# A change to a kernel

A Trainium2 kernel in Tile for eight cores. Each change is traced through the code before it is run; then its result is given, and at the end why.

## The inputs

From the reference program:

~~~python
D_MODEL = 1024
BATCH = 1
SEQ = 256
DEPTH = 2
GRID_W = 64
CTX_LEN = 256
N_HEADS = 8
N_KV_HEADS = 2
HEAD_DIM = 64
GROUP = N_HEADS // N_KV_HEADS
WINDOW = 128
BLOCK = 128
ROPE_BASE = 10000.0
ROPE_FREQS = HEAD_DIM // 4
CONF_W = 256
CONF_K = 31
SC_W = 256
SC_K = 3
FN_W = 256
FN_GROUPS = 4
FN_GROUP_W = FN_W // FN_GROUPS
N_BRANCH = 4
Q_W = N_HEADS * HEAD_DIM
KV_W = N_KV_HEADS * HEAD_DIM
IN_SIZES = (Q_W, KV_W, KV_W, 2 * CONF_W, SC_W, SC_W, SC_W, FN_W, N_BRANCH * D_MODEL)
IN_W = Q_W + 2 * KV_W + 2 * CONF_W + 3 * SC_W + FN_W + N_BRANCH * D_MODEL
D_FF = 2816
FFN_K = 3
EPS = 1e-6
NEG_INF = -1e30
kernel_name = "hybrid_parallel_mixer_dit_block"
_drawn_inputs = setup_float32
def setup_float32(seed: int = 0) -> dict:
    key = jax.random.key(0)
    ks = jax.random.split(key, 25)
    D = D_MODEL
    def nrm(k, shape, s):
        return jax.random.normal(k, shape, jnp.float32) * s
    return {
        "x": nrm(ks[0], (BATCH, SEQ, D), 1.0),
        "c": nrm(ks[1], (BATCH, D), 1.0),
        "ctx": nrm(ks[2], (BATCH, CTX_LEN, D), 1.0),
        "c_ctx": nrm(ks[3], (D,), 1.0),
        "w_ada": nrm(ks[4], (DEPTH, D, 6 * D), 0.5 * D ** -0.5),
        "b_ada": nrm(ks[5], (DEPTH, 6 * D), 0.02),
        "g_mix": 1.0 + nrm(ks[6], (DEPTH, D), 0.02),
        "w_in": nrm(ks[7], (DEPTH, D, IN_W), D ** -0.5),
        "attn_sink": nrm(ks[8], (DEPTH, N_HEADS), 1.0),
        "conf_dw_w": nrm(ks[9], (DEPTH, CONF_K, CONF_W), CONF_K ** -0.5),
        "conf_dw_b": nrm(ks[10], (DEPTH, CONF_W), 0.02),
        "conf_ln_g": 1.0 + nrm(ks[11], (DEPTH, CONF_W), 0.02),
        "conf_ln_b": nrm(ks[12], (DEPTH, CONF_W), 0.02),
        "sc_w": nrm(ks[13], (DEPTH, SC_K, SC_W), SC_K ** -0.5),
        "w_br_attn": nrm(ks[14], (DEPTH, Q_W, D), Q_W ** -0.5),
        "w_br_conf": nrm(ks[15], (DEPTH, CONF_W, D), CONF_W ** -0.5),
        "w_br_sconv": nrm(ks[16], (DEPTH, SC_W, D), SC_W ** -0.5),
        "w_br_fourier": nrm(ks[17], (DEPTH, FN_W, D), FN_W ** -0.5),
        "w_out": nrm(ks[18], (DEPTH, D, D), D ** -0.5),
        "g_ffn": 1.0 + nrm(ks[19], (DEPTH, D), 0.02),
        "w_up": nrm(ks[20], (DEPTH, D, 2 * D_FF), D ** -0.5),
        "ffn_dw_w": nrm(ks[21], (DEPTH, FFN_K, D_FF), FFN_K ** -0.5),
        "ffn_dw_b": nrm(ks[22], (DEPTH, D_FF), 0.02),
        "w_down": nrm(ks[23], (DEPTH, D_FF, D), D_FF ** -0.5),
        "g_final": 1.0 + nrm(ks[24], (D,), 0.02),
    }
def setup_float32(seed=0):
    import zlib
    import numpy as np
    out = dict(_drawn_inputs(seed))
    spreads = {}
    factors = {'ctx': 3.307,
     'g_mix': 4.827,
     'attn_sink': 8.0,
     'conf_dw_b': 64.0,
     'conf_ln_g': 200.0,
     'conf_ln_b': 200.0,
     'g_ffn': 20.199,
     'ffn_dw_b': 29.533,
     'g_final': 23.077}
    for name, (base, spread) in spreads.items():
        noise = np.random.default_rng([zlib.crc32(name.encode()), seed]).standard_normal(out[name].shape)
        drawn = base * np.exp(spread * noise) if base else spread * noise
        out[name] = __import__('jax').numpy.asarray(drawn.astype(out[name].dtype))
    for name, factor in factors.items():
        out[name] = (out[name] * factor).astype(out[name].dtype)
    return out
def setup_inputs():
    return {k: jnp.asarray(v).astype(jnp.bfloat16) for k, v in setup_float32(0).items()}
~~~

## The kernel

This version passes the check below. Parts that the changes do not touch are left out, as marked.

~~~python
import numpy as np
import ml_dtypes
from concourse import mybir
import concourse.bass as bass
bf = mybir.dt.bfloat16
f32 = mybir.dt.float32
i32 = mybir.dt.int32
AF = mybir.ActivationFunctionType
ALU = mybir.AluOpType
AX = mybir.AxisListType
E8 = ("core_a", "core_b", "hbm")
G = [list(range(8))]
EPS = 1e-6
C, X = 0, 1
# ... lines 15 to 32 left out
def const_tables():
    p = np.arange(128)
    ident = np.eye(128)
# ... lines 36 to 54 left out
    shared = np.concatenate(
        [ident, perm, mask0, mask1, rep, np.cos(ang), np.sin(ang), ct, st], axis=1
# ... lines 57 to 65 left out
def kernel(tc, ins, outs):
    nc = tc.nc
    V, S, PE, GP, SP = nc.vector, nc.scalar, nc.tensor, nc.gpsimd, nc.sync
# ... lines 69 to 72 left out
    from contextlib import ExitStack
    with ExitStack() as es:
        W = es.enter_context(tc.sbuf_pool(name="weights", bufs=1))
        A = es.enter_context(tc.sbuf_pool(name="acts", bufs=1))
        T2 = es.enter_context(tc.sbuf_pool(name="temps", bufs=2))
        PS = es.enter_context(tc.psum_pool(name="psmm", bufs=4))
        PQ = es.enter_context(tc.psum_pool(name="pssm", bufs=4))
# ... lines 80 to 83 left out
        def wt(shape, dt=bf, base="w", tag=None):
            n = nm(base)
            return W.tile(shape, dt, name=n, tag=tag if tag is not None else n)
        BUFS = {"h": 4, "yrc": 2, "yrs": 2, "yrf": 2, "yra": 2, "gate": 4, "ex8": 5, "pd": 1,
                "sr": 3, "us": 2, "ysc": 2, "yfn": 2, "ya": 2, "vt": 3, "qT": 2, "kT": 3, "m": 2, "gd": 2,
                "xsnd": 2, "msnd": 2, "ssnd": 2, "yconf": 2, "rb": 2, "s2": 2, "rs": 3}
        def at(shape, dt=bf, base="a"):
            n = nm(base)
# ... lines 92 to 98 stand in the diff
            return PS.tile([128, 512], f32, name=nm("ps"), tag="mm")
        def psq():
            return PQ.tile([128, 512], f32, name=nm("pq"), tag="sm")
        def load(out, in_):
            return SP.dma_start(out=out, in_=in_)
        def loada(out, in_):
            return S.dma_start(out=out, in_=in_)
        ccol = wt([128, 2])
        load(ccol[:, 0:1], ins["c"].rearrange("o p -> p o"))
        loada(ccol[:, 1:2], ins["c_ctx"].rearrange("(p o) -> p o", o=1))
        xt = [at([128, 2, 1024], bf, "h") for _ in range(2)]
        xo = [at([128, 2, 128], bf, "xo") for _ in range(2)]
        src = [ins["ctx"][0], ins["x"][0]]
# ... lines 112 to 121 stand in the diff
        cosr = cst[:, 544:800]
        sinr = cst[:, 800:1056]
        ct = cst[:, 1056:1568].rearrange("p (k t) -> p k t", k=2)
        st = cst[:, 1568:2080].rearrange("p (k t) -> p k t", k=2)
# ... lines 126 to 130 left out
        Win, Wgt, Wbr, Wo, Wup, Wdn = ([None, None] for _ in range(6))
        def load_in(l):
            w = ins["w_in"][l].rearrange("(k p) c -> p k c", p=128)
            Win[l] = wt([128, 8, 416], tag="Win")
# ... lines 135 to 140 left out
            ):
                load(Win[l][:, :, o : o + n], w[:, :, bass.ds(off, n)])
                if l == 0 and o == 352:
                    load_small()
        def load_gt(l):
            w = ins["w_in"][l].rearrange("(k p) c -> p k c", p=128)
            Wgt[l] = wt([128, 8, 4, 128], tag="big0" if l else None)
            for i in (2, 3, 0, 1):
                load(Wgt[l][:, :, i, :], w[:, :, bass.ds(pid * 128 + 2304 + 1024 * i, 128)])
# ... lines 150 to 165 left out
        def load_br(l):
            Wbr[l] = wt([128, 10, 128])
            Wo[l] = wt([128, 8, 128])
            load(Wbr[l][:, 4:6, :], ins["w_br_conf"][l].rearrange("(q h) c -> q h c", h=2))
# ... lines 170 to 173 left out
        def load_ffn(l):
# ... lines 175 to 177 left out
            for k in range(0, 8, 4):
                for v in range(2):
                    load(Wup[l][:, k : k + 4, v, :], w[:, k : k + 4, bass.ds(pid * 352 + 2816 * v, 352)])
# ... lines 181 to 186 left out
        for s in (C, X):
            load(xo[s][:], src[s].rearrange("(t p) d -> p t d", p=128)[:, :, bass.ds(pid * 128, 128)])
# ... lines 189 to 193 left out
        for i, nme in enumerate(("conf_ln_g", "conf_ln_b")):
# ... lines 195 to 209 left out
        V.tensor_copy(identf[:], ident)
        def rsqrt_cols(ss, n, scale, base="rs"):
            v = tt_([128, n], f32, "msv")
            V.tensor_scalar(v[:], ss, scale, EPS, ALU.mult, ALU.add)
            h = tt_([128, n], i32, "rsh")
            V.tensor_scalar(h[:], v[:].bitcast(i32), 1, None, ALU.arith_shift_right)
            vh = tt_([128, n], f32, "rsv")
            V.tensor_scalar(vh[:], v[:], -0.5, None, ALU.mult)
            y = at([128, n], f32, "rs")
            V.tensor_scalar(y[:].bitcast(i32), h[:], -1, 0x5F3759DF, ALU.mult, ALU.add)
            a = tt_([128, n], f32, "rsa")
            for _ in range(2):
                for t in range(n):
# ... lines 223 to 232 stand in the diff
        def exchange(stream, sends):
            with tc.collective(
                replica_groups=G, shared_outs=[d for d, _, _ in sends], sems=len(sends), stream=stream
            ) as cc:
                incs = []
                for (d, sr, kw), sem in zip(sends, cc.sems):
                    incs.append(cc.remote_dma_broadcast_einops(d, sr, remote_sem=sem, **kw))
                for (d, sr, kw), sem, inc in zip(sends, cc.sems, incs):
                    cc.wait_inc(sem, inc, acquire=[d])
# ... lines 242 to 247 stand in the diff
        V.tensor_scalar(hc_[:], ccol[:], 0.5, None, ALU.mult)
        silc = wt([128, 2])
        V.scalar_tensor_tensor(silc[:], th[:], 1.0, hc_[:], ALU.add, ALU.mult)
        m0 = psq()
        for j in range(16):
            PE.matmul(m0[:, 2 * j : 2 * j + 2], lhsT=ada0[:, 128 * j : 128 * j + 128], rhs=silc[:], start=True, stop=True)
# ... lines 254 to 256 left out
        exchange("m", [(m0r[:], m0s[:], AG)])
        colb = psq()
        PE.matmul(colb[:, 0:96], lhsT=rows_b[:, :], rhs=ident[0:96, 0:96], start=True, stop=True)
        bada = wt([128, 96], f32)
        V.tensor_copy(bada[:], colb[:, 0:96])
        colg = psq()
        PE.matmul(colg[:, 0:16], lhsT=rows_g[:], rhs=ident[0:16, 0:16], start=True, stop=True)
        gmixc = wt([128, 16], f32)
        V.tensor_copy(gmixc[:], colg[:, 0:16])
        gmix = lambda l: gmixc[:, 8 * l : 8 * l + 8]
# ... lines 267 to 273 stand in the diff
            j1 = at([128, 1024], bf, "ex8")
            V.scalar_tensor_tensor(j1[:], xt[s][:, 1, :], 1.0, xt[s][:, 1, :], ALU.mult, ALU.mult, accum_out=ssq[:, 1:2])
            _, y_ = rsqrt_cols(ssq[:], 2, 1.0 / 1024)
            dg0 = tt_([128, 2, 128], bf, "dg0")
# ... lines 278 to 284 stand in the diff
                        PE.matmul(
                            p[:, 256 * kk + 128 * t : 256 * kk + 128 * t + 128],
                            lhsT=xt[s][:, t, 128 * (2 * k2 + kk) : 128 * (2 * k2 + kk) + 128],
# ... lines 288 to 290 left out
        V.tensor_reduce(m0f[:], m0r[:].rearrange("p r j -> p j r"), AX.X, ALU.add)
        m0v = m0f[:].rearrange("p (i s) -> p s i", s=2)
        Amix = [[None, None], [None, None]]
        Bmix = [[None, None], [None, None]]
        Affn = [[None, None], [None, None]]
# ... lines 296 to 302 stand in the diff
            a_ = wt([128, 8], f32)
# ... lines 304 to 310 stand in the diff
                if k % 2 == 0:
                    V.tensor_scalar(hT[0][s][:, k, :], p, a_, b_, ALU.mult, ALU.add)
                else:
                    S.activation(hT[0][s][:, k, :], p, AF.Identity, scale=a_, bias=b_)
        def load_xm(s):
            p = psq()
            for t in range(2):
                PE.matmul(p[:, 128 * t : 128 * t + 128], lhsT=xo[s][:, t, :], rhs=ident, start=True, stop=True)
            S.copy(xm[s][:], p[:, 0:256])
        cvp = psq()
        PE.matmul(cvp[:, 0:16], lhsT=rows_c[:].rearrange("i j c -> i (j c)"), rhs=ident[0:16, 0:16], start=True, stop=True)
        cvc = wt([128, 16], f32)
        V.tensor_scalar(cvc[:], cvp[:, 0:16], 0.5, None, ALU.mult)
        cdg = [wt([128, 8, 32]) for _ in range(2)]
        def mk_cdg(l):
            V.tensor_tensor(
                cdg[l][:], rep.unsqueeze(1).broadcast_to([128, 8, 32]),
                cvc[:, 8 * l : 8 * l + 8].unsqueeze(2).broadcast_to([128, 8, 32]), ALU.mult,
            )
        mk_cdg(0)
        cdp = psq()
        PE.matmul(cdp[0:32, 0:8], lhsT=rows_d[:], rhs=ident[0:8, 0:8], start=True, stop=True)
        cdc = wt([32, 8], f32)
        V.tensor_copy(cdc[:], cdp[0:32, 0:8])
        sdg = wt([32, 6, 32])
        V.tensor_tensor(
            sdg[:], ident[0:32, 0:32].unsqueeze(1).broadcast_to([32, 6, 32]),
            cdc[:, 2:8].unsqueeze(2).broadcast_to([32, 6, 32]), ALU.mult,
# ... lines 339 to 345 left out
        def more_params():
            V.tensor_scalar(lnh[:], lnc[:].rearrange("p i l h -> p (i l h)"), 0.5, None, ALU.mult)
            colf = psq()
            PE.matmul(colf[:, 0:24], lhsT=rows_a[:, :], rhs=ident[0:24, 0:24], start=True, stop=True)
            V.tensor_copy(gfc24[:], colf[:, 0:24])
            ffp = psq()
            for j in range(3):
                n = 128 if j < 2 else 96
                PE.matmul(ffp[0:n, 8 * j : 8 * j + 8], lhsT=rows_e[:, 128 * j : 128 * j + n], rhs=ident[0:8, 0:8], start=True, stop=True)
# ... lines 355 to 363 left out
        def mk_fdg(l):
            for j in range(3):
                n = 128 if j < 2 else 96
                for k in range(3):
                    V.tensor_scalar(fdg[l][0:n, j, k, 0:n], ident[0:n, 0:n], ffc[0:n, j, 3 * l + k : 3 * l + k + 1], None, ALU.mult)
        fbias = lambda l, j, n: ffc[0:n, j, 6 + l : 7 + l]
        full = wt([128, 2, 96], f32)
        def rest_mods(l):
# ... lines 372 to 385 left out
            for v, dst in ((0, Bb_mix), (3, Bb_ffn)):
# ... lines 387 to 391 left out
                dst[l] = bb
            for s in (C, X):
                si = 1 - s
                f = lambda v: full[:, si, 48 * l + 8 * v : 48 * l + 8 * v + 8]
                if l == 1:
                    a_ = wt([128, 8], f32)
                    V.scalar_tensor_tensor(a_[:], f(1), 1.0, gmix(1), ALU.add, ALU.mult)
                    Amix[1][s] = a_
                    if s == C:
                        continue
                a_ = wt([128, 8], f32)
                V.scalar_tensor_tensor(a_[:], f(4), 1.0, gffn(l), ALU.add, ALU.mult)
                Affn[l][s] = a_
                for v, dst, sc in ((2, gt1, 0.5), (5, gt2, 1.0)):
# ... lines 406 to 408 left out
                    dst[l][s] = g_
        def shift_rows(groups, bb, n):
            t = wt([2, n])
            o = 0
            for fn, wd in groups:
                p = psq()
                for k in range(8):
                    PE.matmul(p[0:2, 0:wd], lhsT=bb[:, k, :], rhs=fn(k), start=(k == 0), stop=(k == 7))
                S.copy(t[:, o : o + wd], p[0:2, 0:wd])
                o += wd
            return t
        def shift_ffn(l):
            return shift_rows([(lambda k: Wup[l][:, k, 0, :], 352), (lambda k: Wup[l][:, k, 1, :], 352)], Bb_ffn[l], 704)
        def shift_in(l):
            return shift_rows(
                [(lambda k: Win[l][:, k, :], 416), (lambda k: Wgt[l][:, k, :, :].rearrange("p g c -> p (g c)"), 512)],
                Bb_mix[l], 928,
            )
        glu = [at([128, 264], bf, "glu") for _ in range(2)]
        cxb = [at([32, 258], bf, "cxb") for _ in range(2)]
        abf = [at([128, 3, 2, 258], bf, "abf") for _ in range(2)]
        stdz = [at([128, 2, 2], bf, "stdz") for _ in range(2)]
        for s in (C, X):
            V.memset(glu[s][:], 0.0)
            V.memset(cxb[s][:], 0.0)
            V.memset(abf[s][:], 0.0)
            V.memset(stdz[s][:], 0.0)
        class Late:
            pass
# ... lines 438 to 444 stand in the diff
            lt = Late()
            ssum = tt_([128, 2], f32, "ssum")
# ... lines 447 to 479 stand in the diff
            else:
# ... lines 481 to 500 stand in the diff
                hi = min(256, 263 - o)
# ... lines 502 to 521 stand in the diff
                r2 = tt_([128, 256], bf, "r2")
                V.tensor_tensor(r1[:], qk[:], cosr, ALU.mult)
# ... lines 524 to 541 stand in the diff
                    cross = s == X and i == 1 - qb
                    PE.matmul(
                        sc_[qb][:, 128 * i : 128 * i + 128], lhsT=qT[:, 128 * qb : 128 * qb + 128],
                        rhs=kt_[:, 128 * b : 128 * b + 128], start=True, stop=not cross,
# ... lines 546 to 635 stand in the diff
            xc = tt_([128, 2, 256], f32, "cxc")
            for h in range(2):
# ... lines 638 to 652 stand in the diff
                S.activation(th[:], xc[:, h, :], AF.Tanh, scale=g_, bias=b_)
# ... lines 654 to 713 stand in the diff
                th = tt_([128, 256], f32, "th32")
                S.activation(th[0:n], pc[0:n, 0:256], AF.Tanh, bias=fbias(l, j, n))
# ... lines 716 to 721 stand in the diff
                for ss in range(2):
                    for j in range(3):
                        n = 128 if j < 2 else 96
                        S_ = 2 * s2 + ss
                        PE.matmul(
                            p[:, 256 * ss : 256 * ss + 256], lhsT=Wdn[l][0:n, j, 128 * S_ : 128 * S_ + 128],
                            rhs=gd[0:n, j, :], start=(j == 0), stop=(j == 2),
                        )
                dst = pd[:, 2 * s2 : 2 * s2 + 2, :].rearrange("p a f -> p (a f)")
                if s2 % 2 == 0:
                    V.tensor_copy(dst, p[:])
                else:
# ... lines 734 to 743 stand in the diff
                "sc": at([128, 2, 256], bf, "yrs"),
                "fn": at([128, 2, 256], bf, "yrf"),
# ... lines 746 to 809 stand in the diff
~~~

## The check

Each version is built for the chip and then run in the instruction-level simulator with its race detector on. The run must end, and the outputs must be finite and agree with the reference within bounds. A version can fail by a data race, a semaphore race, a deadlock, NaN or inf, wrong values, a read of memory that it has not written, or a refusal by the build. The simulator fills memory that was never written with NaN and refuses most reads of bytes that still belong to an earlier tile. Tile gives a tile its slot at its first write; tiles of one tag take their slots in the order in which the code first writes them, while other ready work may be reordered; a deadlock over slots is found when the kernel is built. The race detector takes semaphore waits and drains, with what follows from them, as order. Queue order serves between TensorE's matmuls and transposes, except in the row-tile case below; on another engine it does not order a compute instruction's write after an earlier compute instruction's read, whatever the distance. It also counts as data races, when nothing orders them, two engines on one PSUM bank and 32-partition quadrant, reads included; two matmuls from different row tiles of one tiling mode into one bank and quadrant; and two Pool instructions in which different Q7 cores both read or both write the same 16 partitions, the cores being counted from each operand's start partition. A wait on an engine's compute instruction covers its earlier compute instructions. Most reads of SBUF or PSUM bytes last written under another tensor's name are refused, padding included.

## Change 1, to the kernel above

~~~diff
--- before.py
+++ after.py
@@ -92,7 +92,7 @@
             if base in BUFS:
                 return A.tile(shape, dt, name=n, tag=base, bufs=BUFS[base])
             return A.tile(shape, dt, name=n, tag=n)
-        ONE = ("mg1", "mg2", "mg12", "cxc", "csq", "dg", "gl", "scx", "scb", "xsq")
+        ONE = ("mg1", "mg2", "mg12", "cxc", "csq", "dg", "gl", "xsq")
         def tt_(shape, dt, tag):
             return T2.tile(shape, dt, name=nm(tag), tag=tag, bufs=1 if tag in ONE else 2)
         def psum():
@@ -112,10 +112,10 @@
         cst = wt([128, 2080])
         ident = cst[:, 0:128]
         ada0 = wt([128, 2048], tag="big2")
-        loada(xt[C][:], src[C].rearrange("(t p) d -> p t d", p=128))
+        loada(xt[X][:], src[X].rearrange("(t p) d -> p t d", p=128))
         load(cst[:, 0:128], sh_dram[:, 0:128])
         load(ada0[:], ins["w_ada"][0][:, 0:2048])
-        loada(xt[X][:], src[X].rearrange("(t p) d -> p t d", p=128))
+        loada(xt[C][:], src[C].rearrange("(t p) d -> p t d", p=128))
         perm = cst[:, 128:256]
         masks = [cst[:, 256:384], cst[:, 384:512]]
         rep = cst[:, 512:544]
@@ -223,10 +223,12 @@
                     V.scalar_tensor_tensor(a[:, t : t + 1], y[:, t : t + 1], vh[:, t : t + 1], y[:, t : t + 1], ALU.mult, ALU.mult)
                 V.scalar_tensor_tensor(y[:], a[:], 1.5, y[:], ALU.add, ALU.mult)
             return v, y
-        def bcast_rows(y):
+        def bcast_diag(y):
             dg = tt_([128, 2, 128], f32, "dg")
             for t in range(2):
                 V.tensor_scalar(dg[:, t, :], identf[:], y[:, t : t + 1], None, ALU.mult)
+            return dg
+        def bcast_mm(dg):
             pb = psq()
             PE.matmul(pb[:, 0:256], lhsT=onesf[:], rhs=dg[:].rearrange("p t q -> p (t q)"), start=True, stop=True)
             return pb[:, 0:256]
@@ -242,6 +244,8 @@
         AG = dict(repeat="R p f -> S p R f")
         def AGP(h):
             return dict(repeat="R (p h) f -> S (R p) h f", sizes={"h": h})
+        ET = mybir.EngineType
+        es.enter_context(tc.manual_schedule(engines={ET.PE, ET.DVE, ET.Activation, ET.Pool}))
         th = tt_([128, 2], f32, "sil")
         S.activation(th[:], ccol[:], AF.Tanh, scale=0.5)
         hc_ = tt_([128, 2], f32, "silh")
@@ -267,7 +271,7 @@
         xm = [at([128, 256], f32, "xm") for _ in range(2)]
         hT = [[at([128, 8, 256], bf, "h") for _ in range(2)], [None, None]]
         pts_ = [[], []]
-        for s in (C, X):
+        for s in (X, C):
             ssq = tt_([128, 2], f32, "ssq")
             j0 = at([128, 1024], bf, "ex8")
             S.activation(j0[:], xt[s][:, 0, :], AF.Square, accum_out=ssq[:, 0:1])
@@ -278,7 +282,7 @@
             for t in range(2):
                 V.tensor_scalar(dg0[:, t, :], ident, y_[:, t : t + 1], None, ALU.mult)
             for k2 in range(4):
-                p = psum() if s == C else psq()
+                p = psum() if s == X else psq()
                 pts_[s].append(p)
                 for kk in range(2):
                     for t in range(2):
@@ -296,7 +300,7 @@
         gt1 = [[None, None], [None, None]]
         gt2 = [[None, None], [None, None]]
         Bb_mix, Bb_ffn = [None, None], [None, None]
-        for s in (C, X):
+        for s in (X, C):
             si = 1 - s
             b_ = wt([128, 8], f32)
             V.tensor_tensor(b_[:], m0v[:, si, 0:8], bada[:, 0:8], ALU.add)
@@ -304,7 +308,7 @@
             V.scalar_tensor_tensor(a_[:], m0v[:, si, 8:16], 1.0, bada[:, 8:16], ALU.add, ALU.add)
             V.tensor_tensor(a_[:], a_[:], gmix(0), ALU.mult)
             Amix[0][s], Bmix[0][s] = a_, b_
-        for s in (C, X):
+        for s in (X, C):
             for k in range(8):
                 p = pts_[s][k // 2][:, 256 * (k % 2) : 256 * (k % 2) + 256]
                 a_, b_ = Amix[0][s][:, k : k + 1], Bmix[0][s][:, k : k + 1]
@@ -438,7 +442,7 @@
         def arrive(s, sr, xr, A_):
             h = at([128, 8, 256], bf, "h")
             for k in range(8):
-                if k in (2, 5):
+                if k in (2, 4, 7):
                     S.activation(h[:, k, :], xr[:, k, :], AF.Identity, scale=A_[:, k : k + 1])
                 else:
                     V.tensor_scalar(h[:, k, :], xr[:, k, :], A_[:, k : k + 1], None, ALU.mult)
@@ -447,33 +451,34 @@
             V.tensor_reduce(ssum[:], sr[:].rearrange("p r t -> p t r"), AX.X, ALU.add)
             v, y = rsqrt_cols(ssum[:], 2, 1.0 / 1024)
             lt.y = y
+            lt.dg = bcast_diag(y)
             V.tensor_tensor(stdz[s][:, :, 1 - s], v[:], y[:], ALU.mult)
-            pb = bcast_rows(y)
-            rb = at([128, 256], f32, "rb")
-            S.copy(rb[:], pb)
-            lt.rb = rb
+            return h, lt
+        def scales(s, lt):
+            pb = bcast_mm(lt.dg)
             pr = psq()
             for t in range(2):
                 PE.matmul(pr[0:2, 128 * t : 128 * t + 128], lhsT=stdz[s][:, t, :], rhs=ident, start=True, stop=True)
             s2 = at([2, 256], bf, "s2")
             S.copy(s2[:], pr[0:2, 0:256])
+            rb = at([128, 256], f32, "rb")
+            V.tensor_copy(rb[:], pb)
+            lt.rb = rb
             lt.s2 = s2
-            return h, lt
         def proj(p, lhs, h, lt=None, wb=None):
             for k in range(8):
                 PE.matmul(p, lhsT=lhs(k), rhs=h[:, k, :], start=(k == 0), stop=(k == 7 and lt is None))
-            if lt is not None:
+            if lt is not None and wb is not None:
                 PE.matmul(p, lhsT=wb, rhs=lt.s2[:], start=False, stop=True)
-        def proj_tok(p, rhs, h, t, lt=None, wb=None):
-            for k in range(8):
-                PE.matmul(p, lhsT=h[:, k, 128 * t : 128 * t + 128], rhs=rhs(k), start=(k == 0), stop=(k == 7 and lt is None))
-            if lt is not None:
-                PE.matmul(p, lhsT=lt.s2[:, 128 * t : 128 * t + 128], rhs=wb, start=False, stop=True)
         kc_store = [None, None]
         vc_store = [None, None]
-        def values(l, p, lt, h, wb):
+        def values(l, p, h, lt, wb):
             for t in range(2):
-                proj_tok(p[:, 64 * t : 64 * t + 64], lambda k: Win[l][:, k, 352:416], h, t, lt, wb[:, 352:416] if lt else None)
+                o = p[:, 64 * t : 64 * t + 64]
+                for k in range(8):
+                    PE.matmul(o, lhsT=h[:, k, 128 * t : 128 * t + 128], rhs=Win[l][:, k, 352:416], start=(k == 0), stop=(k == 7 and lt is None))
+                if lt is not None:
+                    PE.matmul(o, lhsT=lt.s2[:, 128 * t : 128 * t + 128], rhs=wb[:, 352:416], start=False, stop=True)
             vt = at([128, 2, 64], bf, "vt")
             if lt is None:
                 S.copy(vt[:].rearrange("p t c -> p (t c)"), p[:, 0:128])
@@ -481,20 +486,59 @@
                 for t in range(2):
                     S.activation(vt[:, t, :], p[:, 64 * t : 64 * t + 64], AF.Identity, scale=lt.y[:, t : t + 1])
             return vt
+        def gates(l, h, lt, wb, out):
+            for a, b in ((2, 3), (0, 1)):
+                p = psum()
+                for i, g in enumerate((a, b)):
+                    proj(p[:, 256 * i : 256 * i + 256], lambda k: Wgt[l][:, k, g, :], h, lt, wb[:, 416 + 128 * g : 544 + 128 * g] if lt else None)
+                    if i == 0:
+                        yield
+                gt_ = at([128, 512], bf, "gate")
+                if lt is None:
+                    S.activation(gt_[:], p[:], AF.Tanh, scale=0.5)
+                else:
+                    gl = tt_([128, 512], f32, "gl")
+                    V.tensor_tensor(
+                        gl[:].rearrange("p (a t) -> p a t", a=2), p[:].rearrange("p (a t) -> p a t", a=2),
+                        lt.rb[:].unsqueeze(1).broadcast_to([128, 2, 256]), ALU.mult,
+                    )
+                    S.activation(gt_[:], gl[:], AF.Tanh, scale=0.5)
+                out.append(gt_)
+                yield
         def local(l, s, yr, h, lt=None, wb=None):
-            def pj(p, o, n):
-                proj(p, lambda k: Win[l][:, k, o : o + n], h, lt, wb[:, o : o + n] if lt else None)
-            def late(p, n, dt=f32):
+            def late(p, n):
                 if lt is None:
                     return p
-                t = tt_([128, 256], dt, "lt1")
+                t = tt_([128, 256], f32, "lt1")
                 V.tensor_tensor(t[0:n], p, lt.rb[0:n], ALU.mult)
                 return t[0:n]
-            p = psum()
+            def pj(d_, o, n):
+                proj(d_, lambda k: Win[l][:, k, o : o + n], h, lt)
+            def fin(d_, o, n):
+                if lt is not None:
+                    PE.matmul(d_, lhsT=wb[:, o : o + n], rhs=lt.s2[:], start=False, stop=True)
+            p, pk, p2 = psum(), psum(), psum()
             pj(p[:, 0:256], 0, 128)
+            pj(pk[:, 0:256], 224, 128)
+            if lt is not None:
+                pj(p2[0:96, 0:256], 128, 96)
+                scales(s, lt)
+            fin(p[:, 0:256], 0, 128)
+            fin(pk[:, 0:256], 224, 128)
             p1 = late(p[:, 0:256], 128)
             th = tt_([128, 256], f32, "th32")
             S.activation(th[32:64], p1[0:32], AF.Tanh, scale=0.5)
+            qT = at([64, 256], bf, "qT")
+            kT = at([64, 256], bf, "kT")
+            if s == X:
+                qk = tt_([128, 256], bf, "qk")
+                if lt is None:
+                    S.copy(qk[:], pk[:, 0:256])
+                else:
+                    V.tensor_tensor(qk[:], pk[:, 0:256], lt.rb[:], ALU.mult)
+            else:
+                V.tensor_copy(qT[:], pk[0:64, 0:256])
+                S.copy(kT[:], pk[64:128, 0:256])
             for j in range(4):
                 o = 15 - 8 * j
                 lo = max(0, -o)
@@ -502,20 +546,14 @@
                 V.scalar_tensor_tensor(
                     glu[s][32 * j : 32 * j + 32, o + lo : o + hi], th[32:64, lo:hi], 1.0, p1[32:64, lo:hi], ALU.add, ALU.mult
                 )
-            pj(p[:, 256:512], 224, 128)
-            pc = psq()
-            for i in range(8):
-                PE.matmul(pc[0:32, 0:256], lhsT=cdg[l][:, i, :], rhs=glu[s][:, i : i + 256], start=(i == 0), stop=(i == 7))
-            us = at([32, 256], bf, "us")
-            V.tensor_scalar(us[:], pc[0:32, 0:256], cdc[:, l : l + 1], None, ALU.add)
-            qT = at([64, 256], bf, "qT")
-            kT = at([64, 256], bf, "kT")
+            if lt is None:
+                pj(p2[0:96, 0:256], 128, 96)
+            fin(p2[0:96, 0:256], 128, 96)
+            vt = values(l, psum(), h, lt, wb)
+            if s == C:
+                kc_store[l], vc_store[l] = kT, vt
+            yield
             if s == X:
-                qk = tt_([128, 256], bf, "qk")
-                if lt is None:
-                    S.copy(qk[:], p[:, 256:512])
-                else:
-                    V.tensor_tensor(qk[:], p[:, 256:512], lt.rb[:], ALU.mult)
                 pr = psq()
                 PE.matmul(pr[:, 0:256], lhsT=perm, rhs=qk[:], start=True, stop=True)
                 r1 = tt_([128, 256], bf, "r1")
@@ -524,18 +562,27 @@
                 V.tensor_tensor(r2[:], pr[:, 0:256], sinr, ALU.mult)
                 V.tensor_tensor(qT[:], r1[0:64, :], r2[0:64, :], ALU.add)
                 V.tensor_tensor(kT[:], r1[64:128, :], r2[64:128, :], ALU.add)
-            else:
-                V.tensor_copy(qT[:], p[0:64, 256:512])
-                S.copy(kT[:], p[64:128, 256:512])
-            p2 = psum()
-            vt = values(l, p2, lt, h, wb)
-            if s == C:
-                kc_store[l], vc_store[l] = kT, vt
+            pc = psq()
+            for i in range(8):
+                PE.matmul(pc[0:32, 0:256], lhsT=cdg[l][:, i, :], rhs=glu[s][:, i : i + 256], start=(i == 0), stop=(i == 7))
+            us = at([32, 256], bf, "us")
+            S.activation(us[:], pc[0:32, 0:256], AF.Identity, bias=cdc[:, l : l + 1])
+            exchange(f"c{s}", [(yr["conf"][:], us[:], AGP(2))])
+            p2l = late(p2[0:96, 0:256], 96)
+            fT = tt_([64, 256], bf, "fT")
+            S.copy(fT[:], p2l[0:64])
+            xs = tt_([128, 256], f32, "scx")
+            bs = xs[0:32]
+            S.copy(xs[96:128], p2l[64:96])
+            S.copy(bs, p1[64:96])
+            V.tensor_tensor(cxb[s][:, 1:257], p1[96:128], xs[96:128], ALU.mult)
+            yield
             ya = at([64, 256], bf, "ya")
             keys = [(kc_store[l], vc_store[l], 0), (kc_store[l], vc_store[l], 1)]
             if s == X:
                 keys = [(kT, vt, 0), (kT, vt, 1)] + keys
             nk = len(keys)
+            pes, dens, esks = [], [], []
             sc_ = [psq() for _ in range(2)]
             for qb in range(2):
                 for i, (kt_, _, b) in enumerate(keys):
@@ -546,90 +593,74 @@
                     )
                     if cross:
                         PE.matmul(sc_[qb][:, 128 * i : 128 * i + 128], lhsT=ident, rhs=masks[qb], start=False, stop=True)
-            pj(p2[0:96, 256:512], 128, 96)
-            p2l = late(p2[0:96, 256:512], 96)
-            fT = tt_([64, 256], bf, "fT")
-            S.copy(fT[:], p2l[0:64])
-            xs = tt_([128, 256], f32, "scx")
-            bs = tt_([32, 256], f32, "scb")
-            S.copy(xs[96:128], p2l[64:96])
-            S.copy(bs[:], p1[64:96])
-            V.tensor_tensor(cxb[s][:, 1:257], p1[96:128], xs[96:128], ALU.mult)
-            dgrs, pes = [], []
             for qb in range(2):
                 ps_ = sc_[qb]
                 mx = tt_([128, 1], f32, "mx")
                 V.reduce_max(mx[:], ps_[:, 0 : 128 * nk], axis=AX.X)
                 nmx = tt_([128, 1], f32, "nmx")
                 V.tensor_scalar(nmx[:], mx[:], -0.125, nsink[:, l : l + 1], ALU.mult, ALU.min)
-                pe_ = tt_([128, 512], bf, "pexp")
-                den = tt_([128, 1], f32, "den")
+                pe_ = tt_([128, 128 * nk], bf, f"pexp{s}")
+                den = tt_([128, 1], f32, f"den{s}")
                 S.activation(pe_[:, 0 : 128 * nk], ps_[:, 0 : 128 * nk], AF.Exp, scale=0.125, bias=nmx[:], accum_out=den[:])
-                esk = tt_([128, 1], f32, "esk")
+                esk = tt_([128, 1], f32, f"esk{s}")
                 S.activation(esk[:], sinkf[:, l : l + 1], AF.Exp, bias=nmx[:])
-                V.tensor_tensor(den[:], den[:], esk[:], ALU.add)
-                dgr = tt_([128, 128], bf, "dgr")
-                V.reciprocal(den[:], den[:])
-                V.tensor_scalar(dgr[:], ident, den[:], None, ALU.mult)
-                dgrs.append(dgr)
                 pes.append(pe_)
-            py = psq()
-            for qb in range(2):
-                pT = psq()
-                for i in range(nk):
-                    PE.matmul(pT[:, 128 * i : 128 * i + 128], lhsT=pes[qb][:, 128 * i : 128 * i + 128], rhs=dgrs[qb][:], start=True, stop=True)
-                pts = tt_([128, 512], bf, "pts")
-                if qb == 0:
-                    V.tensor_copy(pts[:, 0 : 128 * nk], pT[:, 0 : 128 * nk])
-                else:
-                    S.copy(pts[:, 0 : 128 * nk], pT[:, 0 : 128 * nk])
-                for i, (_, vt_, b) in enumerate(keys):
-                    PE.matmul(py[0:64, 128 * qb : 128 * qb + 128], lhsT=vt_[:, b, :], rhs=pts[:, 128 * i : 128 * i + 128], start=(i == 0), stop=(i == nk - 1))
-            V.tensor_copy(ya[:], py[0:64, 0:256])
+                dens.append(den)
+                esks.append(esk)
+            yield
             pf = psq()
             for t in range(2):
                 PE.matmul(pf[:, 64 * t : 64 * t + 64], lhsT=fT[:, 128 * t : 128 * t + 128], rhs=w2, start=True, stop=True)
             fw = tt_([128, 2, 64], bf, "fw")
+            pc2 = psq()
+            for i in range(3):
+                PE.matmul(pc2[0:32, 0:256], lhsT=sdg[:, 3 * l + i, :], rhs=cxb[s][:, i : i + 256], start=(i == 0), stop=(i == 2))
+            ysc = at([32, 256], bf, "ysc")
             V.tensor_copy(fw[:].rearrange("p t c -> p (t c)"), pf[:, 0:128])
+            dgrs = []
+            for qb in range(2):
+                den = dens[qb]
+                V.tensor_tensor(den[:], den[:], esks[qb][:], ALU.add)
+                V.reciprocal(den[:], den[:])
+                dgr = tt_([128, 128], bf, f"dgr{s}")
+                V.tensor_scalar(dgr[:], ident, den[:], None, ALU.mult)
+                dgrs.append(dgr)
+            V.tensor_tensor(ysc[:], pc2[0:32, 0:256], bs, ALU.mult)
+            yield
             n_ = 0
             for half, tab in ((0, ct), (1, st)):
                 for t in range(2):
                     PE.matmul(pf[0:32, 256:512], lhsT=fw[:, t, 32 * half : 32 * half + 32], rhs=tab[:, t, :], start=(n_ == 0), stop=(n_ == 3))
                     n_ += 1
             yfn = at([32, 256], bf, "yfn")
+            ptss = []
+            for qb in range(2):
+                pT = psq()
+                for i in range(nk):
+                    PE.matmul(pT[:, 128 * i : 128 * i + 128], lhsT=pes[qb][:, 128 * i : 128 * i + 128], rhs=dgrs[qb][:], start=True, stop=True)
+                pts = tt_([128, 128 * nk], bf, f"pts{s}")
+                if qb == 0:
+                    V.tensor_copy(pts[:, 0 : 128 * nk], pT[:, 0 : 128 * nk])
+                else:
+                    S.copy(pts[:, 0 : 128 * nk], pT[:, 0 : 128 * nk])
+                ptss.append(pts)
             S.copy(yfn[:], pf[0:32, 256:512])
-            pc2 = psq()
-            for i in range(3):
-                PE.matmul(pc2[0:32, 0:256], lhsT=sdg[:, 3 * l + i, :], rhs=cxb[s][:, i : i + 256], start=(i == 0), stop=(i == 2))
-            ysc = at([32, 256], bf, "ysc")
-            V.tensor_tensor(ysc[:], pc2[0:32, 0:256], bs[:], ALU.mult)
-            gts = []
-            for a, b in ((2, 3), (0, 1)):
-                p = psum()
-                for i, g in enumerate((a, b)):
-                    proj(p[:, 256 * i : 256 * i + 256], lambda k: Wgt[l][:, k, g, :], h, lt, wb[:, 416 + 128 * g : 544 + 128 * g] if lt else None)
-                gt_ = at([128, 512], bf, "gate")
-                if lt is None:
-                    S.activation(gt_[:], p[:], AF.Tanh, scale=0.5)
-                else:
-                    gl = tt_([128, 512], f32, "gl")
-                    V.tensor_tensor(
-                        gl[:].rearrange("p (a t) -> p a t", a=2), p[:].rearrange("p (a t) -> p a t", a=2),
-                        lt.rb[:].unsqueeze(1).broadcast_to([128, 2, 256]), ALU.mult,
-                    )
-                    S.activation(gt_[:], gl[:], AF.Tanh, scale=0.5)
-                gts.append(gt_)
+            yield
+            py = psq()
+            for qb in range(2):
+                for i, (_, vt_, b) in enumerate(keys):
+                    PE.matmul(py[0:64, 128 * qb : 128 * qb + 128], lhsT=vt_[:, b, :], rhs=ptss[qb][:, 128 * i : 128 * i + 128], start=(i == 0), stop=(i == nk - 1))
+            V.tensor_copy(ya[:], py[0:64, 0:256])
             exchange(
                 s,
                 [
-                    (yr["conf"][:], us[:], AGP(2)),
                     (yr["sc"][:], ysc[:], AGP(2)),
                     (yr["fn"][:], yfn[:], AGP(2)),
                     (yr["attn"][:], ya[:], AGP(4)),
                 ],
             )
-            return gts
-        def conf_norm(l, u):
+            yield
+        def conf_norm(l, u, out):
             pm = psq()
             for h in range(2):
                 PE.matmul(pm[:, 0:256], lhsT=ones256, rhs=u[:, h, :], start=(h == 0), stop=(h == 1))
@@ -638,15 +669,19 @@
                 V.tensor_tensor(xc[:, h, :], u[:, h, :], pm[:, 0:256], ALU.subtract)
             sq = tt_([128, 2, 256], bf, "csq")
             S.activation(sq[:].rearrange("p h f -> p (h f)"), xc[:].rearrange("p h f -> p (h f)"), AF.Square)
+            yield
             pv = psq()
             for t in range(2):
                 for h in range(2):
                     PE.matmul(pv[:, t : t + 1], lhsT=sq[:, h, 128 * t : 128 * t + 128], rhs=ones[:, 0:1], start=(h == 0), stop=(h == 1))
             _, y_ = rsqrt_cols(pv[:, 0:2], 2, 1.0 / 256)
-            pb = bcast_rows(y_)
+            dg = bcast_diag(y_)
+            yield
+            pb = bcast_mm(dg)
             yc = at([128, 2, 256], bf, "yconf")
             for h in range(2):
                 V.tensor_tensor(xc[:, h, :], xc[:, h, :], pb, ALU.mult)
+            for h in range(2):
                 g_ = lnh[:, 2 * l + h : 2 * l + h + 1]
                 b_ = lnh[:, 4 + 2 * l + h : 5 + 2 * l + h]
                 th = tt_([128, 256], f32, "th32")
@@ -654,60 +689,80 @@
                 vv = tt_([128, 256], f32, "v32")
                 V.tensor_scalar(vv[:], xc[:, h, :], g_, b_, ALU.mult, ALU.add)
                 V.scalar_tensor_tensor(yc[:, h, :], th[:], 1.0, vv[:], ALU.add, ALU.mult)
-            return yc
+            out.append(yc)
+            yield
         def send_x(s, po, g, xr, sr):
             snd = at([128, 256], bf, "xsnd")
             V.scalar_tensor_tensor(snd[:], po, g[:], xm[s][:], ALU.mult, ALU.add)
-            V.scalar_tensor_tensor(xm[s][:], po, g[:], xm[s][:], ALU.mult, ALU.add)
             sq = tt_([128, 256], bf, "xsq")
             S.activation(sq[:], snd[:], AF.Square)
+            V.scalar_tensor_tensor(xm[s][:], po, g[:], xm[s][:], ALU.mult, ALU.add)
+            yield
             pq = psq()
             for t in range(2):
                 PE.matmul(pq[:, t : t + 1], lhsT=sq[:, 128 * t : 128 * t + 128], rhs=ones[:, 0:1], start=True, stop=True)
             ss = at([128, 2], f32, "ssnd")
             V.tensor_copy(ss[:], pq[:, 0:2])
             exchange(s, [(xr[:], snd[:], AG), (sr[:], ss[:], AG)])
+            yield
         def merge(l, s, yr, gts, xr, sr):
+            ycs = []
+            cn = conf_norm(l, yr["conf"], ycs)
+            next(cn)
+            yield
+            next(cn)
+            yield
+            next(cn)
             z1 = psum()
             for h in range(2):
                 PE.matmul(z1[:, 0:256], lhsT=Wbr[l][:, 6 + h, :], rhs=yr["sc"][:, h, :], start=(h == 0), stop=(h == 1))
             for h in range(2):
                 PE.matmul(z1[:, 256:512], lhsT=Wbr[l][:, 8 + h, :], rhs=yr["fn"][:, h, :], start=(h == 0), stop=(h == 1))
-            yc = conf_norm(l, yr["conf"])
-            z2 = psum()
-            for h in range(2):
-                PE.matmul(z2[:, 256:512], lhsT=Wbr[l][:, 4 + h, :], rhs=yc[:, h, :], start=(h == 0), stop=(h == 1))
-            for h in range(4):
-                PE.matmul(z2[:, 0:256], lhsT=Wbr[l][:, h, :], rhs=yr["attn"][:, h, :], start=(h == 0), stop=(h == 3))
             t1 = tt_([128, 512], f32, "mg1")
             V.scalar_tensor_tensor(t1[:], gts[0][:], 1.0, z1[:], ALU.add, ALU.mult)
             t12 = tt_([128, 256], f32, "mg12")
             V.tensor_tensor(t12[:], t1[:, 0:256], t1[:, 256:512], ALU.add)
+            yield
+            yc = ycs[0]
+            z2 = psum()
+            for h in range(4):
+                PE.matmul(z2[:, 0:256], lhsT=Wbr[l][:, h, :], rhs=yr["attn"][:, h, :], start=(h == 0), stop=(h == 3))
+            for h in range(2):
+                PE.matmul(z2[:, 256:512], lhsT=Wbr[l][:, 4 + h, :], rhs=yc[:, h, :], start=(h == 0), stop=(h == 1))
             t2 = tt_([128, 512], f32, "mg2")
+            V.scalar_tensor_tensor(t2[:, 0:256], gts[1][:, 0:256], 1.0, z2[:, 0:256], ALU.add, ALU.mult)
+            V.tensor_tensor(t12[:], t12[:], t2[:, 0:256], ALU.add)
             V.scalar_tensor_tensor(t2[:, 256:512], gts[1][:, 256:512], 1.0, z2[:, 256:512], ALU.add, ALU.mult)
-            V.tensor_tensor(t12[:], t12[:], t2[:, 256:512], ALU.add)
-            V.scalar_tensor_tensor(t2[:, 0:256], gts[1][:, 0:256], 1.0, z2[:, 0:256], ALU.add, ALU.mult)
             m_ = at([128, 256], bf, "m")
-            V.tensor_tensor(m_[:], t12[:], t2[:, 0:256], ALU.add)
+            V.tensor_tensor(m_[:], t12[:], t2[:, 256:512], ALU.add)
             mr = at([128, 8, 256], bf, "ex8")
             exchange(s, [(mr[:], m_[:], AG)])
+            yield
             po = psum()
             for k in range(8):
                 PE.matmul(po[:, 0:256], lhsT=Wo[l][:, k, :], rhs=mr[:, k, :], start=(k == 0), stop=(k == 7))
-            send_x(s, po[:, 0:256], gt1[l][s], xr, sr)
+            yield from send_x(s, po[:, 0:256], gt1[l][s], xr, sr)
         def ffn(l, s, xr_in, sr_in, wb, xr_out, sr_out):
             h, lt = arrive(s, sr_in, xr_in, Affn[l][s])
             gd = at([128, 3, 256], bf, "gd")
-            for j in range(3):
+            ps = []
+            def wcols(j):
+                return 128 if j < 2 else 96
+            def up(j):
+                n = wcols(j)
+                pair = [psum(), psum()]
+                for v in range(2):
+                    proj(pair[v][0:n, 0:256], lambda k: Wup[l][:, k, v, 128 * j : 128 * j + n], h, lt)
+                ps.append(pair)
+            def fin(j):
+                n = wcols(j)
+                for v in range(2):
+                    p = ps[j][v][0:n, 0:256]
+                    PE.matmul(p, lhsT=wb[:, 352 * v + 128 * j : 352 * v + 128 * j + n], rhs=lt.s2[:], start=False, stop=True)
+                for v in range(2):
+                    V.tensor_tensor(abf[s][0:n, j, v, 1:257], ps[j][v][0:n, 0:256], lt.rb[0:n], ALU.mult)
+            def conv(j):
                 n = 128 if j < 2 else 96
-                p = psum()
-                for v in range(2):
-                    proj(p[0:n, 256 * v : 256 * v + 256], lambda k: Wup[l][:, k, v, 128 * j : 128 * j + n], h, lt,
-                         wb[:, 352 * v + 128 * j : 352 * v + 128 * j + n])
-                V.tensor_tensor(
-                    abf[s][0:n, j, :, 1:257], p[0:n].rearrange("p (a t) -> p a t", a=2),
-                    lt.rb[0:n].unsqueeze(1).broadcast_to([n, 2, 256]), ALU.mult,
-                )
                 pc = psq()
                 for k in range(3):
                     PE.matmul(pc[0:n, 0:256], lhsT=fdg[l][0:n, j, k, 0:n], rhs=abf[s][0:n, j, 0, k : k + 256], start=(k == 0), stop=(k == 2))
@@ -716,6 +771,20 @@
                 u = tt_([128, 256], f32, "v32")
                 V.scalar_tensor_tensor(u[0:n], pc[0:n, 0:256], fbias(l, j, n), abf[s][0:n, j, 1, 1:257], ALU.add, ALU.mult)
                 V.scalar_tensor_tensor(gd[0:n, j, :], th[0:n], 1.0, u[0:n], ALU.add, ALU.mult)
+            up(0)
+            up(1)
+            yield
+            scales(s, lt)
+            fin(0)
+            fin(1)
+            up(2)
+            conv(0)
+            yield
+            fin(2)
+            conv(1)
+            yield
+            conv(2)
+            yield
             pd = at([128, 8, 256], bf, "pd")
             for s2 in range(4):
                 p = psum()
@@ -734,10 +803,23 @@
                     S.copy(dst, p[:])
             rc = at([128, 8, 256], bf, "ex8")
             exchange(s, [(rc[:], pd[:], dict(rearrange="R p S f -> S p R f"))])
+            yield
             po = psum()
             for k in range(8):
                 PE.matmul(po[:, 0:256], lhsT=ident, rhs=rc[:, k, :], start=(k == 0), stop=(k == 7))
-            send_x(s, po[:, 0:256], gt2[l][s], xr_out, sr_out)
+            yield from send_x(s, po[:, 0:256], gt2[l][s], xr_out, sr_out)
+        def ctx_kv(r2c, wb):
+            hC, ltC = arrive(C, r2c[1], r2c[0], Amix[1][C])
+            p = psum()
+            proj(p[0:64, 0:256], lambda k: Win[1][:, k, 288:352], hC, ltC)
+            yield
+            scales(C, ltC)
+            PE.matmul(p[0:64, 0:256], lhsT=wb[:, 288:352], rhs=ltC.s2[:], start=False, stop=True)
+            kc1 = at([64, 256], bf, "kT")
+            V.tensor_tensor(kc1[:], p[0:64, 0:256], ltC.rb[0:64], ALU.mult)
+            vc1 = values(1, psum(), hC, ltC, wb)
+            kc_store[1], vc_store[1] = kc1, vc1
+            yield
         def mk_yr():
             return {
                 "conf": at([128, 2, 256], bf, "yrc"),
@@ -746,64 +828,80 @@
                 "attn": at([128, 4, 256], bf, "yra"),
             }
         mx_ = lambda: (at([128, 8, 256], bf, "ex8"), at([128, 8, 2], f32, "sr"))
-        r1, r2 = [None, None], [None, None]
+        def go(*gens):
+            for g in gens:
+                next(g, None)
         yrs = [mk_yr() for _ in range(2)]
-        g0 = [None, None]
-        g0[C] = local(0, C, yrs[C], hT[0][C])
-        g0[X] = local(0, X, yrs[X], hT[0][X])
+        g0 = [[], []]
+        lX = local(0, X, yrs[X], hT[0][X])
+        lC = local(0, C, yrs[C], hT[0][C])
+        gX = gates(0, hT[0][X], None, None, g0[X])
+        gC = gates(0, hT[0][C], None, None, g0[C])
+        go(lX, lC, lX, lC, lX, gX, lC, lX, gX, lX, lC, lX, lC, gX, lC, gX)
         more_params()
+        load_xm(X)
         load_xm(C)
-        load_xm(X)
+        rX, rC = mx_(), mx_()
+        mX = merge(0, X, yrs[X], g0[X], *rX)
+        mC = merge(0, C, yrs[C], g0[C], *rC)
+        go(mX, gC, mX, gC)
+        mk_fdg(0)
+        go(mX, gC, mX)
         rest_mods(0)
-        mk_fdg(0)
+        go(gC, mC, mX, mC)
         load_in(1)
         load_gt(1)
-        r1[C] = mx_()
-        merge(0, C, yrs[C], g0[C], *r1[C])
-        r1[X] = mx_()
-        merge(0, X, yrs[X], g0[X], *r1[X])
+        go(mX, mC)
         wbf0 = shift_ffn(0)
+        go(mC)
         rest_mods(1)
         load_ffn(1)
         load_br(1)
-        r2[C] = mx_()
-        ffn(0, C, r1[C][0], r1[C][1], wbf0, *r2[C])
-        r2[X] = mx_()
-        ffn(0, X, r1[X][0], r1[X][1], wbf0, *r2[X])
+        qX, qC = mx_(), mx_()
+        fX = ffn(0, X, rX[0], rX[1], wbf0, *qX)
+        go(mC, fX, mC, fX, fX, fX, fX)
+        fC = ffn(0, C, rC[0], rC[1], wbf0, *qC)
+        go(fC, fC, fX, fC, fX, fC)
         mk_fdg(1)
         mk_cdg(1)
         wbi1 = shift_in(1)
+        go(fC)
+        hX, ltX = arrive(X, qX[1], qX[0], Amix[1][X])
+        yr1 = mk_yr()
+        g1 = []
+        lX = local(1, X, yr1, hX, ltX, wbi1)
+        gX = gates(1, hX, ltX, wbi1, g1)
+        go(lX, fC, lX, fC)
         wbf1 = shift_ffn(1)
-        hC, ltC = arrive(C, r2[C][1], r2[C][0], Amix[1][C])
-        p = psum()
-        proj(p[0:64, 256:512], lambda k: Win[1][:, k, 288:352], hC, ltC, wbi1[:, 288:352])
-        kc1 = at([64, 256], bf, "kT")
-        V.tensor_tensor(kc1[:], p[0:64, 256:512], ltC.rb[0:64], ALU.mult)
-        vc1 = values(1, p, ltC, hC, wbi1)
-        kc_store[1], vc_store[1] = kc1, vc1
-        hX, ltX = arrive(X, r2[X][1], r2[X][0], Amix[1][X])
-        yr1 = mk_yr()
-        g1 = local(1, X, yr1, hX, ltX, wbi1)
+        kv = ctx_kv(qC, wbi1)
+        go(gX, kv, gX, kv, lX, gX, lX, gX, lX, lX)
         r3 = mx_()
         r4 = mx_()
-        merge(1, X, yr1, g1, *r3)
-        ffn(1, X, r3[0], r3[1], wbf1, *r4)
+        mX = merge(1, X, yr1, g1, *r3)
+        go(mX, mX, mX, mX, mX, mX)
+        fX = ffn(1, X, r3[0], r3[1], wbf1, *r4)
+        go(fX, fX, fX, fX, fX)
         gfd = wt([128, 8, 128])
         for k in range(8):
             V.tensor_scalar(gfd[:, k, :], ident, gfin[:, k : k + 1], None, ALU.mult)
+        go(fX, fX)
         ssum = tt_([128, 2], f32, "ssum")
-        V.tensor_reduce(ssum[:], r4[1][:].rearrange("p r t -> p t r"), AX.X, ALU.add)
-        _, y_ = rsqrt_cols(ssum[:], 2, 1.0 / 1024)
         ot = at([128, 2, 1024], bf, "h")
+        ps = []
         for t in range(2):
             for hf in range(2):
                 p = psum()
                 for kk in range(4):
                     k = 4 * hf + kk
                     PE.matmul(p[:, 128 * kk : 128 * kk + 128], lhsT=r4[0][:, k, 128 * t : 128 * t + 128], rhs=gfd[:, k, :], start=True, stop=True)
+                ps.append(p)
+        V.tensor_reduce(ssum[:], r4[1][:].rearrange("p r t -> p t r"), AX.X, ALU.add)
+        _, y_ = rsqrt_cols(ssum[:], 2, 1.0 / 1024)
+        for t in range(2):
+            for hf in range(2):
                 dst = ot[:, t, 512 * hf : 512 * hf + 512]
                 if hf == 0:
-                    V.tensor_scalar(dst, p[:], y_[:, t : t + 1], None, ALU.mult)
+                    V.tensor_scalar(dst, ps[2 * t + hf][:], y_[:, t : t + 1], None, ALU.mult)
                 else:
-                    S.activation(dst, p[:], AF.Identity, scale=y_[:, t : t + 1])
+                    S.activation(dst, ps[2 * t + hf][:], AF.Identity, scale=y_[:, t : t + 1])
             SP.dma_start(out=outs[0][0, 128 * t : 128 * t + 128, :], in_=ot[:, t, :])
~~~

### Trace

**Step 1. Hunks in order.**
- `ONE`: drops `scx` and `scb`, so `scx` gets 2 buffers and the `scb` tile goes.
- Loads of `xt[X]` and `xt[C]` swap places on the ACT queue.
- `bcast_rows` splits into `bcast_diag` (tile `dg`, one buffer) and `bcast_mm` (bank `sm`).
- `tc.manual_schedule(engines={ET.PE, ET.DVE, ET.Activation, ET.Pool})` is entered for the rest of the kernel.
- Prologue loops run X first; the four X tiles are now tag `mm`, the C tiles tag `sm`.
- `arrive` splits, `scales` is new, `proj` can leave its group open, `values` takes its own bank.
- `gates`, `local`, `conf_norm`, `send_x`, `merge`, `ffn` and `ctx_kv` become generators; new tags are `pexp{s}`, `den{s}`, `esk{s}`, `dgr{s}`, `pts{s}`; conf gets streams `c{s}`.
- The driver interleaves these with `go(...)`.
- The final projection does its matmuls before the statistics.

**Step 2. New memory names and spans.** `bs = xs[0:32]` replaces the `scb` tile. `S.copy(bs, p1[64:96])` writes it in the stage that allocates `xs`, and `V.tensor_tensor(ysc[:], pc2[0:32, 0:256], bs, ALU.mult)` reads it two stages later. Each stream has its own `xs` under two buffers, so C does not evict X. Partitions 0-31 and 96-127 are written, and only those are read. This closes on the two buffers.

**Step 3. Single-buffer tags across yields.** Can `dg` block itself? In `conf_norm` it is made in mX's second advance and consumed in the third; mC's first advance comes later, in `go(gC, mC, mX, mC)`. In `ffn`, fX makes it in stage 1 and reads it in stage 2, and fC starts only after fX's fifth. `cxc` lives from mX 1 to mX 3, before mC 1; `mg12` from mX 3 to mX 4, before mC 3. The orders in the `go` lists close all three.

**Step 4. Pool `sm` in the prologue.** m0, colb and colg are tiles 0-2, and the four C tiles are 3-6. The visible copies of colb and colg precede the C tiles; the evacuation of m0 lies in left-out lines. `cvp` is the next `sm` tile, and follows the hT loop that reads all C tiles. X's four `mm` tiles are read in the same loop, so `mm` is empty when `local` begins.

**Step 5. Pool `mm` in `local`, stage 1, layer 0, X.** The pool has `bufs=4`; each tile is `[128, 512]` f32, that is 2048 bytes, one whole bank. With `sm` all eight banks are taken, so `mm` can never hold five tiles. `lt is None`, so the order is: `pj(p...)`, `pj(pk...)`, the reads of pk into qk, then `pj(p2[0:96, 0:256], 128, 96)`, then `values(l, psum(), h, lt, wb)`. That makes four tiles: Xp, Xpk, Xp2, Xv. What is finished at the yield?
- Xpk: last read by `S.copy(qk[:], pk[:, 0:256])`, finished.
- Xv: last read by `S.copy(vt[:]...)`, finished.
- Xp: `late` returns `p` itself when `lt is None`, so `p1` is the bank. `S.copy(bs, p1[64:96])` and the `cxb` multiply read it in stage 2.
- Xp2: `p2l` is also the bank, read by `S.copy(fT[:], p2l[0:64])` and `S.copy(xs[96:128], p2l[64:96])` in stage 2.

So two banks stay held across the yield.

**Step 6. The next trip.** The driver reads `go(lX, lC, lX, lC, ...)`, so C's stage 1 precedes X's stage 2. C's first writes in order:
- Cp takes the bank of Xpk or Xv. Held: Xp, Xp2, Cp.
- Cpk takes the other. Held: four.
- `V.tensor_copy(qT...)` and `S.copy(kT...)` read Cpk, which frees it.
- Cp2 takes that bank. Held: Xp, Xp2, Cp, Cp2.
- `values` needs a fifth bank for Cv.

Cp and Cp2 are read in C's stage 2; Xp and Xp2 in X's stage 2. Does anything free one before Cv? Only instructions coded after Cv do.

**Step 7. Can the later readers overtake?** Without the manual context, ready work could go ahead: the copies of Xp2 and Xp need nothing from Cv, so X's stage 2 would free a bank. The added context names PE, DVE and Activation, with the stages hand-interleaved as their issue order. The Trainium skill states that the ScalarE queue is strict FIFO, so what is placed later there cannot start earlier. Follow the cycle in code order:
- PE: the Cv matmul waits for a free `mm` bank.
- ACT: `S.copy(vt[:].rearrange(...), p[:, 0:128])` for C waits for that matmul.
- ACT, behind it: X stage 2's `us` activation, then the copies `fT`, `xs[96:128]`, `bs`, which are the reads that release Xp2 and, with the DVE multiply, Xp.
- C's stage 2 lies further behind.

ACT waits on PE, and PE waits on a bank that only ACT's later copies release. The cycle is closed, independent of timing. It does rest on the context holding coded order, which is what its name and engine set express; its body is not printed.

**Step 8. Later places.** Layer 1's `local` holds p and p2 beside one `po` of fC: three banks, then four at most. It also turns p1 and p2 into SBUF tiles through `lt1`. `ffn` fills four banks in stage 1 and frees them in `fin(0)` and `fin(1)` before `up(2)`. `gates` in layer 0 starts after both stage 2 runs. Only the first interleave exceeds four.

**Step 9. Open accumulation groups.** `proj` leaves p, pk and p2 open in layer 1 while `scales` writes `sm` banks. Each open group owns a separate bank, so no first matmul clears its bits; `fin` closes each with `start=False, stop=True`. No fault here.

**Step 10. Weighing.** No race or wrong value was found in the places traced. The single fault is five live `mm` tiles against four banks in the second `local` advance, met at the build before any simulation. The forecast is a slot deadlock; the remaining doubt is how strictly the manual context holds coded order.

Verdict before the run: it deadlocks (chance of passing: 14 in 100).

### Result

The version deadlocked.

~~~text
concourse.bass_interp.DeadlockException: Deadlock detected!
Tile ps120_503 (needed by I-504, InstMatmult from kernel.py::479) is waiting for a slot of tag 'mm' of pool 'psmm' (bufs=4); all of that tag's slots are held by ps105_410, ps107_412, ps114_466, ps116_468.
Tile w250_1025 (needed by I-1026, InstDMACopy from kernel.py::103) is waiting for a slot of tag 'Win' of pool 'weights' (bufs=1); all of that tag's slots are held by w19_138.
If the tiles on a line above must be live at the same time, raise bufs= for their tag or give some of them another tag.
Core 0, ins I-505, InstMatmult from kernel.py::479 deadlocked waiting for instruction I-504, InstMatmult from kernel.py::479 to start in instruction I-505
Core 0, ins I-506, InstMatmult from kernel.py::479 deadlocked waiting for instruction I-505, InstMatmult from kernel.py::479 to start in instruction I-506
Core 0, ins I-513, InstMatmult from kernel.py::479 deadlocked waiting for instruction I-511, InstMatmult from kernels/tile_own_7
~~~

## Trying a fix

Steps 5 to 7 found this fault. Holders ps105, ps107, ps114 and ps116 are Xp, Xp2, Cp and Cp2; ps120, wanted by I-504, is Cv, from the added `psum()` argument. The `Win` line likely follows: its old readers are stuck. The message is cut. Values need p2's spare half.

~~~diff
--- before.py
+++ after.py
@@ -550,5 +550,5 @@
                 pj(p2[0:96, 0:256], 128, 96)
             fin(p2[0:96, 0:256], 128, 96)
-            vt = values(l, psum(), h, lt, wb)
+            vt = values(l, p2[:, 256:384], h, lt, wb)
             if s == C:
                 kc_store[l], vc_store[l] = kT, vt
~~~

C's first advance then peaks at four `mm` banks: Xp, Xp2, Cp and Cp2, the last in the bank that Cpk gave up. Columns 256 to 383 are unused. The group in p2 is closed before the values start theirs, in both layers, so clearing the bank's bits loses no sum, and Tile orders engines on the bank. No memory is added. Left-out lines and the new collective streams, hidden until now, are the main risk. Chance of passing: 77 in 100.

The patched version passed the check.

The pass confirms that the slot cycle is gone and that the new collective streams and single-buffer tags hold in the check; the patched version was not run on a chip. The patch cures the fault. It gives up one part of the change, the separate bank for the values, so Tile orders engines over both halves of p2. `ctx_kv` keeps its own values bank and needs no mending. The `Win` wait follows from printed lines: the tag has one buffer, and I-504, a matmul of `values` that has not run, still has to read `Win[0]`.

## Why change 1 failed

The deciding rule is that a slot returns only after the last read of its tile, and that a fixed issue order keeps that read behind whatever its engine issues before it. The message and `bufs=4` show the full slots and the waiting tile; that the manual context fixes the order is inferred, since its body is not printed. Before the change `local` had no yields and used two `mm` tiles, p and p2, before its gates: the query and key columns lay in p and the values in p2. The streams were coded one after the other, so the last reads of one stream's two tiles came before the other stream's first write.

On a chip. The build stops while the instructions are being ordered, so no program exists and nothing reaches a chip.

The trace in hindsight. Steps 5 to 7 decided it. Step 8's first sentence is false: "holds p and p2 beside one `po` of fC: three banks". In layer 1's first stage `local` writes p, pk, p2 and then the values tile, four tiles with no `po` beside them; `late` frees p, and pk and the values tile are read in that stage. fC's `po` comes only in the next advance, `go(lX, fC, ...)`, when p2 alone is still held, so two banks are in use there. Its conclusion, that layer 1 never needs a fifth bank, holds, and the pass of the patched version agrees. Step 7 inferred from its name that the manual context holds coded order; the deadlock supports that. Step 4 rested on left-out lines for m0. The `Win` wait was not foreseen.

To carry over. When straight-line stages become interleaved generators under a fixed order, count for each tag the tiles whose last read lies after a yield, including reads through names that alias a tile, and add the most tiles of that tag that the other generator holds live at once before that read.
